# A change to a kernel

A Trainium2 kernel in Tile for eight cores. Each change is traced through the code before it is run; then its result is given, and at the end why.

## The inputs

From the reference program:

~~~python
D_MODEL = 1024
BATCH = 1
SEQ = 256
DEPTH = 2
GRID_W = 64
CTX_LEN = 256
EPS = 1e-6
GLA_HEADS = 4
GLA_DV = D_MODEL // 2 // GLA_HEADS
GLA_DK = GLA_DV // 2
GLA_RANK = 16
GLA_NORMALIZER = 16.0
GLA_CHUNK = 64
CONV_CH = D_MODEL // 2
CONV_WIDTH = 31
ATT_HEAD_DIM = 128
ATT_HEADS = D_MODEL // ATT_HEAD_DIM
ATT_KV_HEADS = max(1, ATT_HEADS // 4)
ATT_BLOCK = 128
ROPE_THETA = 10000.0
MOE_GROUPS = 4
MOE_EXPERTS_PER_GROUP = 4
MOE_EXPERTS = MOE_GROUPS * MOE_EXPERTS_PER_GROUP
MOE_TOP_K = 2
MOE_HIDDEN = D_MODEL // 2
N_EVEN = (DEPTH + 1) // 2
N_ODD = DEPTH // 2
EVEN_SPLITS = [GLA_HEADS * GLA_DK, GLA_HEADS * GLA_DK, GLA_HEADS * GLA_DV, GLA_HEADS * GLA_DV,
               GLA_RANK, GLA_RANK, CONV_CH, CONV_CH]
EVEN_IN = int(sum(EVEN_SPLITS))
EVEN_MIX = GLA_HEADS * GLA_DV + CONV_CH
ODD_IN = (ATT_HEADS + 2 * ATT_KV_HEADS) * ATT_HEAD_DIM
ODD_MIX = ATT_HEADS * ATT_HEAD_DIM
kernel_name = "hybrid_gla_conv_gqa_hmoe_dit"
~~~

The reference program's inputs, by name, type and shape, before any split over the cores:

~~~text
x: bfloat16 [1, 256, 1024]
c: bfloat16 [1, 1024]
ctx: bfloat16 [1, 256, 1024]
c_ctx: bfloat16 [1024]
ada_w: bfloat16 [2, 1024, 6144]
ada_b: bfloat16 [2, 6144]
even_w_in: bfloat16 [1, 1024, 2592]
even_dec_w_f: bfloat16 [1, 16, 256]
even_dec_b_f: bfloat16 [1, 256]
even_dec_w_b: bfloat16 [1, 16, 256]
even_dec_b_b: bfloat16 [1, 256]
even_gla_norm_g: bfloat16 [1, 128]
even_conv_w: bfloat16 [1, 31, 1, 512]
even_conv_b: bfloat16 [1, 512]
even_conv_norm_g: bfloat16 [1, 512]
even_conv_norm_b: bfloat16 [1, 512]
even_w_out: bfloat16 [1, 1024, 1024]
odd_w_in: bfloat16 [1, 1024, 1536]
odd_q_norm_g: bfloat16 [1, 128]
odd_k_norm_g: bfloat16 [1, 128]
odd_w_out: bfloat16 [1, 1024, 1024]
moe_w_group: bfloat16 [2, 1024, 4]
moe_b_group: bfloat16 [2, 4]
moe_w_router: bfloat16 [2, 1024, 4, 4]
moe_b_router: bfloat16 [2, 4, 4]
moe_w_gate: bfloat16 [2, 16, 1024, 512]
moe_w_up: bfloat16 [2, 16, 1024, 512]
moe_w_down: bfloat16 [2, 16, 512, 1024]
final_norm_g: bfloat16 [1024]
~~~

## The kernel

This version passes the check below. Parts that the changes do not touch are left out, as marked.

~~~python
from concourse import mybir
import concourse.bass as bass
import numpy as np
from contextlib import ExitStack
import ml_dtypes
G = [list(range(8))]
A = mybir.AluOpType
F = mybir.ActivationFunctionType
X = mybir.AxisListType.X
bf = mybir.dt.bfloat16
f32 = mybir.dt.float32
hf = mybir.dt.float16
ALL = ("core_a", "core_b", "hbm")
HD = ("core_a", "core_b")
EPS = 1e-6
def dump(nc, name, ap):
    pass
def input_shard_spec():
    return {
        "c": (None, ALL),
        "c_ctx": (ALL,),
        "ada_w": (None, ALL, None),
# ... lines 23 to 34 left out
    ident = np.eye(128)
# ... lines 36 to 53 left out
def rope_table():
    t = np.arange(256)
    inv = 10000.0 ** (-np.arange(32) / 32.0)
    ang = np.concatenate([(t // 64)[:, None] * inv, (t % 64)[:, None] * inv], axis=1)
    cos2 = np.repeat(np.cos(ang), 2, axis=1)
    s = np.sin(ang)
    sin2 = np.stack([-s, s], axis=-1).reshape(256, 128)
    return np.concatenate([cos2, sin2], axis=1).astype(np.float32)
def kernel(tc, ins, outs):
    nc = tc.nc
    V, S, P, T = nc.vector, nc.scalar, nc.gpsimd, nc.tensor
# ... lines 65 to 67 left out
    with tc.sbuf_pool(name="sb", bufs=1) as sb, tc.psum_pool(name="ps", bufs=1) as psp, ExitStack() as stack:
        early = stack.enter_context(tc.sbuf_pool(name="early", bufs=1))
        cur = [early]
        def st(shape, dt=bf, name=None):
            return cur[0].tile(shape, dt, name=name)
        def pt_(shape, dt=bf, name=None):
            return sb.tile(shape, dt, name=name)
        def ps32(name="p"):
            return psp.tile([128, 512], f32, name=name, tag="bank", bufs=8)
        def psbf(name="pt", dt=bf):
            return psp.tile([128, 1024], dt, name=name, tag="bank", bufs=8)
        last = {"act": None, "table": None}
        def after(inst, dep, kind=mybir.DependencyClass.NoSync):
            tc.add_manual_dep(inst.ins, dep.ins.name, mybir.DependencyInfo(kind, mybir.DependencyReason.DATA), reason="order")
        def table(name):
            i = S.preload_act_table_set(name)
            if last["act"] is not None:
                after(i, last["act"])
            last["table"] = i
        def act(o, i, f, **kw):
            r = S.activation(o, i, f, **kw)
            if last["table"] is not None:
                after(r, last["table"])
            last["act"] = r
            return r
# ... lines 93 to 97 left out
        wd = pt_([128, 2, 4, 1024], name="wd")
        adaw = (ada0[:], wd[:].rearrange("p e f n -> p (e f n)")[:, 0:6144])
        xin = st([128, 4, 1024], name="xin")
# ... lines 101 to 112 left out
        ident = cst[:, 0:128]
# ... lines 114 to 127 left out
        def wsl(dst, start, n, eng):
            eng.dma_start(out=dst, in_=win[:, bass.ds(start, n)].rearrange("(k p) n -> p k n", p=128))
# ... lines 130 to 132 left out
        P.dma_start(out=dwb[0:16, 0:64], in_=ins["even_dec_w_f"][0])
        P.dma_start(out=dwb[16:32, 64:128], in_=ins["even_dec_w_b"][0])
        decb = st([1, 128], name="decb")
        P.dma_start(out=decb[:, 0:64], in_=ins["even_dec_b_f"][:, :])
        P.dma_start(out=decb[:, 64:128], in_=ins["even_dec_b_b"][:, :])
# ... lines 138 to 144 left out
        depth = [2]
        def big(o, i, behind=None):
            d = nc.sync.dma_start(out=o, in_=i)
            if len(bulk) >= depth[0]:
                after(d, bulk[-depth[0]], mybir.DependencyClass.Sync)
            if behind is not None:
                after(d, behind, mybir.DependencyClass.Sync)
            bulk.append(d)
# ... lines 153 to 167 left out
        for h in range(2):
            for j in range(2):
                big(wout[:, h, 2 * j:2 * j + 2], ins["even_w_out"][0].rearrange("(h q j) n -> q h j n", h=2, j=4)[:, h, 2 * j:2 * j + 2])
        rw = pt_([128, 2, 8, 20], name="rw")
        rb = pt_([1, 2, 20], name="rb")
        for l in range(2):
            nc.sync.dma_start(out=rw[:, l, :, 0:4], in_=ins["moe_w_group"][l].rearrange("(k p) n -> p k n", p=128))
            nc.sync.dma_start(out=rw[:, l, :, 4:20], in_=ins["moe_w_router"][l].rearrange("(k p) g e -> p k (g e)", p=128))
        nc.sync.dma_start(out=rb[0:1, :, 0:4], in_=ins["moe_b_group"][:, :].unsqueeze(0))
        nc.sync.dma_start(out=rb[0:1, :, 4:20], in_=ins["moe_b_router"][:, :, :].rearrange("l g e -> l (g e)").unsqueeze(0))
        def down_weights(l, wd):
            for h in range(2):
                for e in range(2):
                    big(wd[:, e, 2 * h:2 * h + 2], ins["moe_w_down"][l, e].rearrange("(k p) n -> p k n", p=128)[:, 2 * h:2 * h + 2])
        def moe_weights(l, mk, tiles=None):
            wg, wu = tiles or (mk([128, 2, 8, 512], name=n_ + "%d" % l) for n_ in ("wg", "wu"))
            for e in range(2):
                for h in range(2):
                    ks = slice(4 * h, 4 * h + 4)
                    big(wg[:, e, ks], ins["moe_w_gate"][l, e].rearrange("(k p) n -> p k n", p=128)[:, ks])
                    big(wu[:, e, ks], ins["moe_w_up"][l, e].rearrange("(k p) n -> p k n", p=128)[:, ks])
            return wg, wu
        mw0 = moe_weights(0, pt_)
        owin = pt_([128, 8, 1536], name="owin")
        for k in range(8):
            big(owin[:, k], ins["odd_w_in"][0, 128 * k:128 * k + 128, :])
        ropet = nc.inline_tensor(rope_table(), name="ropet")
        rope = pt_([128, 256], f32, name="rope")
        V.memset(rope[64:96, 0:128], 1.0)
        V.memset(rope[64:96, 128:256], 0.0)
        for j in (0, 1, 3):
            nc.sync.dma_start(out=rope[32 * j:32 * j + 32, :], in_=ropet[bass.ds(pid * 32, 32), :])
        gqk0 = pt_([128, 128], name="gqk0")
        nc.sync.dma_start(out=gqk0[0:64, :], in_=ins["odd_q_norm_g"][:, :].broadcast_to([64, 128]))
        nc.sync.dma_start(out=gqk0[64:128, :], in_=ins["odd_k_norm_g"][:, :].broadcast_to([64, 128]))
        iot = pt_([128, 64], f32, name="iot")
        iotd = nc.inline_tensor(np.tile(np.arange(64, dtype=np.float32) - 1000.0, (128, 1)), name="iotd")
        nc.sync.dma_start(out=iot[:], in_=iotd[:, :])
        wup = pt_([128, 256], name="wup")
        V.memset(wup[:], 0.0)
        eps = pt_([128, 1], f32, name="eps")
        V.memset(eps[:], EPS)
        onef = pt_([1, 128], f32, name="onef")
        V.memset(onef[:], 1.0)
        identh = pt_([128, 128], hf, name="identh")
        V.tensor_copy(identh[:], ident)
        def tt(o, a, b, op, eng=None):
            return (eng or V).tensor_tensor(o, a, b, op)
        def rstd_from(dst, src, scale):
            act(dst, src, F.Ln, scale=scale, bias=eps[0:dst.shape[0], :])
            act(dst, dst, F.Exp, scale=-0.5)
        def log_sigmoid(o, i, tmp):
            act(tmp, i, F.Abs)
            act(tmp, tmp, F.Exp, scale=-1.0)
            act(tmp, tmp, F.Ln, bias=1.0)
            return V.scalar_tensor_tensor(o, i, 0.0, tmp, A.min, A.subtract)
        def sigmoid(o, i):
            log_sigmoid(o, i, o)
            act(o, o, F.Exp)
        def collective(dst, srcs, kind, pat, dsts=None, **kw):
            with tc.collective(replica_groups=G, shared_outs=[dst], sems=1) as cc:
                (r,) = cc.sems
                inc = 0
                for d, s_ in zip(dsts or [dst], srcs):
                    inc += cc.remote_dma_broadcast_einops(d, s_, remote_sem=r, **{kind: pat}, **kw)
                cc.wait_inc(r, inc, acquire=[dst])
        def warm(n, behind=None):
            p = ps32()
            for i in range(n):
                m = T.matmul(p[:, 0:256], lhsT=wup[:, 0:128], rhs=wup[:], start=True, stop=True)
                if behind is not None and i == 0:
                    after(m, behind)
            return m
        th = st([128, 2], f32, name="th")
        act(th[:], c_sb[:], F.Exp, scale=-1.0)
        sc_ = st([128, 2], hf, name="silc")
# ... lines 244 to 247 left out
        adab = vrT[:]
        def adabias():
            pv = psbf()
            T.transpose(pv[:, 0:96], vr[:], ident[0:96, 0:96])
            V.tensor_copy(vrT[:], pv[:, 0:96])
# ... lines 253 to 327 left out
        def chan(w):
            pp = ps32()
            for k in range(8):
                mi = T.matmul(pp[0:64, 0:256], lhsT=wrc[:, k, w, :], rhs=h0[:, k, 0:256], start=(k == 0), stop=(k == 7))
                if w == 2 and k == 0:
                    after(mi, taps)
                T.matmul(pp[64:128, 0:256], lhsT=wrc[:, k, w, :], rhs=h0[:, k, 256:512], start=(k == 0), stop=(k == 7))
            return pp
# ... lines 336 to 339 left out
        pk = ps32()
        for k in range(8):
            T.matmul(pk[:], lhsT=wk[:, k, :], rhs=h0[:, k, :], start=(k == 0), stop=(k == 7))
        pq = ps32()
        for k in range(8):
            T.matmul(pq[:], lhsT=wq[:, k, :], rhs=h0[:, k, :], start=(k == 0), stop=(k == 7))
        zf = zsb[:].rearrange("p t f -> p (t f)")
        az = st([128, 512], f32, name="az")
        la = st([128, 4, 128], hf, name="la")
        after(log_sigmoid(la[:].rearrange("p t f -> p (t f)"), zf, az[:]), dgl)
        pA = ps32()
        for t in range(4):
            T.matmul(pA[0:64, 128 * t:128 * t + 128], lhsT=la[:, t, 0:64], rhs=mskf, start=True, stop=True)
            T.matmul(pA[64:128, 128 * t:128 * t + 128], lhsT=la[:, t, 64:128], rhs=mskb, start=True, stop=True)
        pL = ps32()
        for t in range(4):
            T.matmul(pL[0:64, 0:8], lhsT=la[:, t, 0:64], rhs=sel[:, t, 0, :], start=(t == 0), stop=(t == 3))
            T.matmul(pL[64:128, 0:8], lhsT=la[:, t, 64:128], rhs=sel[:, t, 1, :], start=(t == 0), stop=(t == 3))
        for t in range(4):
            T.matmul(pL[0:64, 8:16], lhsT=la[:, t, 0:64], rhs=prv[:, t, 0, :], start=(t == 0), stop=(t == 3))
            T.matmul(pL[64:128, 8:16], lhsT=la[:, t, 64:128], rhs=prv[:, t, 1, :], start=(t == 0), stop=(t == 3))
        Ep = st([128, 512], f32, name="Ep")
        En = st([128, 512], f32, name="En")
        eL = st([128, 16], f32, name="eL")
        act(Ep[:], pA[:], F.Exp, scale=1.0 / 16)
        act(En[:], pA[:], F.Exp, scale=-1.0 / 16)
        act(eL[:], pL[:, 0:16], F.Exp, scale=1.0 / 16)
        sg = st([128, 256], f32, name="sg")
        u = st([128, 286], hf, name="u")
        P.memset(u[:, 0:15], 0.0)
        P.memset(u[:, 271:286], 0.0)
        sigmoid(sg[:], pcg[:, 0:256])
        tt(u[:, 15:271], pca[:, 0:256], sg[:], A.mult)
        kt = st([128, 512], name="kt")
        qt = st([128, 512], name="qt")
        tt(kt[:], pk[:], En[:], A.mult)
        V.scalar_tensor_tensor(qt[:], pq[:], 0.125, Ep[:], A.mult, A.mult)
        qs = st([128, 8, 64], name="qs")
        C8 = [128, 8, 64]
        pr_ = chan(0)
        rsil = st([128, 256], f32, name="rsil")
        rg = st([128, 8, 32], hf, name="rg")
        sigmoid(rsil[:], pr_[:, 0:256])
        tt(rg[:].rearrange("p s t -> p (s t)"), pr_[:, 0:256], rsil[:], A.mult)
        pc = ps32()
        for t in range(31):
            T.matmul(pc[:, 0:256], lhsT=diag[:, t, :], rhs=u[:, t:t + 256], start=(t == 0), stop=(t == 30))
        cv = st([128, 8, 32], hf, name="cv")
        act(cv[:].rearrange("p s t -> p (s t)"), pc[:, 0:256], F.Identity, bias=convb)
        dump(nc, "cv", cv[:])
        dump(nc, "rg", rg[:])
        pmm = ps32()
        for j_ in range(80):
            l_, q_ = (j_ + 16) // 48, (j_ + 16) % 48
            T.matmul(pmm[:, 2 * j_:2 * j_ + 2], lhsT=adaw[l_][:, 128 * q_:128 * q_ + 128], rhs=sc_[:], start=True, stop=True)
        msm = st([128, 160], f32, name="msm")
        V.tensor_copy(msm[:], pmm[:, 0:160])
        down_weights(0, wd)
        xT = pt_([128, 8, 64], f32, name="xT")
        pt = psbf()
        for k in range(8):
            T.transpose(pt[:, 64 * k:64 * k + 64], xo[:, 128 * k:128 * k + 128], ident[0:64, 0:64])
        xtc = S.copy(xT[:].rearrange("p k t -> p (k t)"), pt[:, 0:512])
        patf, patb = ps32(), ps32()
        for t in range(4):
            c = slice(128 * t, 128 * t + 128)
            T.matmul(patf[:, c], lhsT=kt[0:64, c], rhs=qt[0:64, c], start=True, stop=True)
            T.matmul(patb[:, c], lhsT=kt[64:128, c], rhs=qt[64:128, c], start=True, stop=True)
        atf = st([128, 4, 128], hf, name="atf")
        atb = st([128, 4, 128], hf, name="atb")
# ... lines 410 to 440 left out
        for s_ in range(7):
            S.copy(Ss[0:64, s_ + 1, :], Ts[0:64, s_, :])
            S.copy(Ss[64:128, bo[s_ + 1], :], Ts[64:128, s_, :])
            if s_ < 6:
                V.scalar_tensor_tensor(Ts[:, s_ + 1, :], Ts[:, s_, :], eL[:, s_:s_ + 1], Us[:, s_ + 1, :], A.mult, A.add)
        tt(qs[:], qt[:].rearrange("p (c t) -> p c t", c=8), eL[:, 8:16].unsqueeze(2).broadcast_to(C8), A.mult)
        po = ps32()
        for r in range(2):
            rr = slice(64 * r, 64 * r + 64)
            for i in range(2):
                t = 2 * r + i
                c = slice(128 * i, 128 * i + 128)
                T.matmul(po[rr, c], lhsT=vt[:, t, :], rhs=atf[:, t, :], start=True, stop=False)
                T.matmul(po[rr, c], lhsT=vt[:, t, :], rhs=atb[:, t, :], start=False, stop=False)
                for h in range(2):
                    ch = 2 * t + h
                    T.matmul(po[rr, 128 * i + 64 * h:128 * i + 64 * h + 64], lhsT=Ss[:, ch, :], rhs=qs[:, ch, :],
                             start=False, stop=(h == 1))
        osb = st([128, 8, 32], hf, name="osb")
        V.tensor_copy(osb[:].rearrange("p s t -> p (s t)"), po[:, 0:256])
        dump(nc, "osb", osb[:])
        mg = st([128, 8, 160], f32, name="mg")
        rgo, cvo, oo = (pt_([128, 4, 64], hf, name=n_) for n_ in ("rgo", "cvo", "oo"))
        with tc.collective(replica_groups=G, shared_outs=[mg[:], rgo[:], cvo[:], oo[:]], sems=4) as cc:
            incs = []
            for q_, (d_, src) in enumerate(((cvo, cv), (rgo, rg), (mg, msm), (oo, osb))):
                if d_ is mg:
                    incs.append(cc.remote_dma_broadcast_einops(mg[:], msm[:], remote_sem=cc.sems[q_], repeat="R p f -> S p R f"))
                    continue
                incs.append(sum(cc.remote_dma_broadcast_einops(d_[:, :, 32 * h:32 * h + 32], src[64 * h:64 * h + 64], remote_sem=cc.sems[q_],
                                rearrange="R (p j) S f -> S (R p) j f", sizes={"j": 4}, strict_dest=False) for h in range(2)))
            for q_, d_ in enumerate((cvo, rgo, mg, oo)):
                cc.wait_inc(cc.sems[q_], incs[q_], acquire=[d_[:]])
        mm = pt_([128, 80, 2], f32, name="mm")
        V.tensor_reduce(mm[:].rearrange("p n c -> p (n c)"), mg[:].rearrange("p r f -> p f r"), X, A.add)
        tt(mm[:], mm[:], adab[:, 16:96].unsqueeze(2).broadcast_to([128, 80, 2]), A.add)
        for q in (2, 5, 8):
            V.tensor_scalar(mm[:, 8 * q:8 * q + 8, :], mm[:, 8 * q:8 * q + 8, :], 1.0, None, A.add)
        g1, sh2, sc2, g2, sh1b, sc1b, g1b, sh2b, sc2b, g2b = (mm[:, 8 * i:8 * i + 8, :] for i in range(10))
        dump(nc, "oo", oo[:])
        def bc32(a):
            return a.unsqueeze(3).broadcast_to([128, a.shape[1], a.shape[2], 32])
        def v4d(a):
            return a.rearrange("p k (c t) -> p k c t", t=32)
        def shift_rows(sh, l, name):
            n = 32 * sh.shape[2]
            sb_ = pt_([128, 8, n], f32, name=name + "sb")
            P.tensor_copy(v4d(sb_[:]), bc32(sh))
            rwf = pt_([128, 8, 20], f32, name=name + "rw")
            P.tensor_copy(rwf[:], rw[:, l])
            rbf = pt_([1, 20], f32, name=name + "rb")
            P.tensor_copy(rbf[:], rb[:, l, :])
            pl = ps32()
            for k in range(8):
                T.matmul(pl[0:n, 0:20], lhsT=sb_[:, k, :], rhs=rwf[:, k, :], start=(k == 0), stop=False)
            T.matmul(pl[0:n, 0:20], lhsT=onef[:, 0:n], rhs=rbf[:], start=False, stop=True)
            base = pt_([n, 20], f32, name=name + "base")
            V.tensor_copy(base[:], pl[0:n, 0:20])
            return sb_, rwf, base
        v4f = pt_([128, 3, 4], f32, name="v4f")
        after(S.copy(v4f[:], v4[:]), xtc)
        glag, cng, cnb = v4f[:, 0, :], v4f[:, 1, :], v4f[:, 2, :]
        N4 = [128, 4, 64]
        mix = pt_([128, 2, 4, 64], hf, name="mix")
        csq = st(N4, name="csq")
        tt(csq[:], cvo[:], cvo[:], A.mult)
        pcs = ps32()
        for j in range(4):
            T.matmul(pcs[:, 0:64], lhsT=ones, rhs=cvo[:, j, :], start=(j == 0), stop=(j == 3))
        for j in range(4):
            T.matmul(pcs[:, 64:128], lhsT=ones, rhs=csq[:, j, :], start=(j == 0), stop=(j == 3))
        mu = st([128, 64], f32, name="mu")
        V.tensor_scalar(mu[:], pcs[:, 0:64], 1.0 / 512, None, A.mult)
        mu2 = st([128, 64], f32, name="mu2")
        tt(mu2[:], mu[:], mu[:], A.mult)
        var = st([128, 64], f32, name="var")
        V.scalar_tensor_tensor(var[:], pcs[:, 64:128], 1.0 / 512, mu2[:], A.mult, A.subtract)
        rstd_from(var[:], var[:], 1.0)
        t2 = st(N4, f32, name="t2")
        tt(t2[:], cvo[:], mu[:].unsqueeze(1).broadcast_to(N4), A.subtract)
        tt(t2[:], t2[:], var[:].unsqueeze(1).broadcast_to(N4), A.mult)
        for j in range(4):
            V.tensor_scalar(t2[:, j, :], t2[:, j, :], cng[:, j:j + 1], cnb[:, j:j + 1], A.mult, A.add)
        t3 = st(N4, f32, name="t3")
        sigmoid(t3[:], t2[:])
        tt(mix[:, 1], t2[:], t3[:], A.mult)
        rgg = st(N4, f32, name="rgg")
        tt(rgg[:], rgo[:], glag.unsqueeze(2).broadcast_to(N4), A.mult)
        osq = st(N4, name="osq")
        tt(osq[:], oo[:], oo[:], A.mult)
        pss = ps32()
        for j in range(4):
            T.matmul(pss[:, 0:64], lhsT=b32, rhs=osq[:, j, :], start=(j == 0), stop=(j == 3))
        ors = st([128, 64], f32, name="ors")
        rstd_from(ors[:], pss[:, 0:64], 1.0 / 128)
        t1 = st(N4, f32, name="t1")
        tt(t1[:], oo[:], rgg[:], A.mult)
        tt(mix[:, 0], t1[:], ors[:].unsqueeze(1).broadcast_to(N4), A.mult)
        pouts = []
        for q in range(2):
            pouts.append((4 * q, 4 * q + 4, ps32()))
        for m_ in (1, 0):
            for k0, _, pout in pouts:
                for d in range(4):
                    for i in range(4):
                        T.matmul(pout[:, 64 * d:64 * d + 64], lhsT=wout[:, m_, i, 128 * (k0 + d):128 * (k0 + d) + 128], rhs=mix[:, m_, i, :],
                                 start=(m_ == 1 and d == 0 and i == 0), stop=(m_ == 0 and i == 3), skip_group_check=True)
        pouts = [(a_, b_, p_[:, 0:256]) for a_, b_, p_ in pouts]
        sr0 = shift_rows(sh2, 0, "s0")
        pfn = psbf()
        T.transpose(pfn[:, 0:8], fn8[:], ident[0:8, 0:8])
        fng = pt_([128, 8], f32, name="fng")[:]
        V.tensor_copy(fng, pfn[:, 0:8])
        def add_mod(xold, parts, g, sc, name):
            n = xold.shape[2]
            xn_ = pt_([128, 8, n], f32, name=name + "x")
            am = pt_([128, 8, n], f32, name=name + "a")
            sq = pt_([128, 8, n], bf, name=name + "q")
            for k0, k1, y in parts:
                ks = slice(k0, k1)
                tt(v4d(xn_[:, ks]), y.rearrange("p (k c t) -> p k c t", k=k1 - k0, t=32), bc32(g[:, ks]), A.mult)
                tt(xn_[:, ks], xn_[:, ks], xold[:, ks], A.add)
                act(sq[:, ks], xn_[:, ks], F.Square)
            for k0, k1, y in parts:
                ks = slice(k0, k1)
                if sc is not None:
                    tt(v4d(am[:, ks]), v4d(xn_[:, ks]), bc32(sc[:, ks]), A.mult)
                else:
                    tt(am[:, ks], xn_[:, ks], fng[:, ks].unsqueeze(2).broadcast_to([128, k1 - k0, n]), A.mult)
            pm = ps32()
            for k in range(8):
                T.matmul(pm[:, 0:n], lhsT=ones, rhs=sq[:, k, :], start=(k == 0), stop=(k == 7))
            r = pt_([128, n], f32, name=name + "r")
            rstd_from(r[:], pm[:, 0:n], 1.0 / 1024)
            return xn_, am, sq, r
        def modulated(am, r, sh, dt, name):
            n = am.shape[2]
            o = st([128, 8, n], dt, name=name)
            for q in range(2):
                ks = slice(4 * q, 4 * q + 4)
                tt(am[:, ks], am[:, ks], r[:].unsqueeze(1).broadcast_to([128, 4, n]), A.mult)
                if len(sh.shape) == 3 and sh.shape[2] == n:
                    tt(o[:, ks], am[:, ks], sh[:, ks], A.add)
                else:
                    tt(v4d(o[:, ks]), v4d(am[:, ks]), bc32(sh[:, ks]), A.add)
            return o
        def moe(am, sq, r, shr, mw, name, late_loads=None):
            shb, rwf, base = shr
            wg, wu = mw
            n = am.shape[2]
            J = n // 16
            sm = lambda shp, nm, dt=f32: st([n] + shp, dt, name=name + nm)
            pl = ps32()
            for k in range(8):
                T.matmul(pl[0:n, 32:33], lhsT=sq[:, k, :], rhs=ones[:, 0:1], start=(k == 0), stop=(k == 7))
            for k in range(8):
                T.matmul(pl[0:n, 0:20], lhsT=am[:, k, :], rhs=rwf[:, k, :], start=(k == 0), stop=(k == 7))
            am2 = st([128, 8, n], hf, name=name + "am2")
            hb = st([128, 8, n], name=name + "hb")
            hr = st([n, 1024], name=name + "hr")
            for q in range(2):
                ks = slice(4 * q, 4 * q + 4)
                tt(am2[:, ks], am[:, ks], r[:].unsqueeze(1).broadcast_to([128, 4, n]), A.mult)
                tt(hb[:, ks], am2[:, ks], shb[:, ks], A.add)
                pth = psbf()
                for k in range(4):
                    T.transpose(pth[0:n, 128 * k:128 * k + 128], hb[:, 4 * q + k, :], ident)
                (V.tensor_copy if q else S.copy)(hr[:, 512 * q:512 * q + 512], pth[0:n, 0:512])
            rt = sm([1], "rt")
            rstd_from(rt[:], pl[0:n, 32:33], 1.0 / 1024)
            lg = sm([20], "lg")
            V.scalar_tensor_tensor(lg[:], pl[0:n, 0:20], rt[:], base[:], A.mult, A.add)
            gm = sm([1], "gm")
            V.tensor_reduce(gm[:], lg[:, 0:4], X, A.max)
            ge, gs = sm([4], "ge"), sm([1], "gs")
            V.tensor_scalar(ge[:], lg[:, 0:4], gm[:], None, A.subtract)
            act(ge[:], ge[:], F.Exp, accum_out=gs[:])
            pen = sm([4], "pen")
            V.tensor_scalar(pen[:], lg[:, 0:4], gm[:], 1e30, A.is_lt, A.mult)
# ... lines 620 to 627 left out
            den, w12 = sm([1], "den"), sm([2], "w12")
            V.scalar_tensor_tensor(den[:], d21[:], 1.0, gs[:], A.add, A.mult)
            V.reciprocal(w12[:, 0:1], den[:])
            tt(w12[:, 1:2], w12[:, 0:1], d21[:], A.mult)
            c1, c2, c3 = sm([16], "c1"), sm([16], "c2"), sm([16], "c3")
            V.tensor_scalar(c1[:], elf, top[:, 0:1], w12[:, 0:1], A.is_equal, A.mult)
            V.tensor_scalar(c3[:], elf, top[:, 1:2], w12[:, 1:2], A.is_equal, A.mult)
            tt(c2[:], c1[:], c3[:], A.add)
            hall = st([128, J, 1024], name=name + "ha")
            call = st([128, J, 2], f32, name=name + "ca")
            with tc.collective(replica_groups=G, shared_outs=[hall[:], call[:]], sems=2) as cc:
                ra, rb_ = cc.sems
                i1 = cc.remote_dma_broadcast_einops(hall[:], hr[:], remote_sem=ra, repeat="R (j p) f -> S (R p) j f", sizes={"j": J}, strict_dest=False)
                i2 = cc.remote_dma_broadcast_einops(call[:], c2[:].rearrange("p (s e) -> p s e", s=8), remote_sem=rb_,
                                                    rearrange="R (j p) S e -> S (R p) j e", sizes={"j": J}, strict_dest=False)
                cc.wait_inc(ra, i1, acquire=[hall[:]])
                cc.wait_inc(rb_, i2, acquire=[call[:]])
            msk = st([128, J, 2], name=name + "mk")
            landed = V.tensor_scalar(msk[:], call[:], 0.0, None, A.is_gt)
            if late_loads is not None:
                late_loads(landed)
            wts = st([128, J, 2], hf, name=name + "wt")
            V.tensor_copy(wts[:], call[:])
            prk = ps32()
            T.matmul(prk[:, 0:2 * J], lhsT=rkm, rhs=msk[:].rearrange("p j e -> p (j e)"), start=True, stop=True)
            rk = st([128, J, 2], f32, name=name + "rk")
            V.tensor_copy(rk[:].rearrange("p j e -> p (j e)"), prk[:, 0:2 * J])
            pj = st([128, J, 2, 64], name=name + "pj")
            PS = [128, J, 2, 64]
            tt(pj[:], iot[:].unsqueeze(1).unsqueeze(1).broadcast_to(PS), rk[:].unsqueeze(3).broadcast_to(PS), A.is_equal)
            table("silu_and_others")
            xg = st([128, 8, 2, J, 64], name=name + "xg")
# ... lines 660 to 679 left out
            NS = J * 64
            hT = st([128, 2, 4, NS], name=name + "hT")
            for e in range(2):
                for f in range(4):
# ... lines 684 to 687 left out
                    sg_ = cur[0].tile([128, NS], f32, name=name + "sg", tag="sg" + name, bufs=2)
# ... lines 689 to 693 left out
            for j in range(J):
                for h in range(2):
# ... lines 696 to 699 left out
                    if h:
                        V.tensor_scalar(ysl[:, j, 512:1024], py[:], ws[:, j:j + 1], None, A.mult)
                    else:
                        S.mul(ysl[:, j, 0:512], py[:], ws[:, j:j + 1])
            ysv = ys[:].rearrange("p s k (j t) -> p k s j t", j=J)
            c = 0
            for j in range(J):
                for q in range(2):
                    pz = ps32()
                    for k in range(4):
                        T.matmul(pz[:, 128 * k:128 * k + 128], lhsT=ysl[:, j, 512 * q + 128 * k:512 * q + 128 * k + 128], rhs=pjT[:, j, :], start=True, stop=True)
                    src = pz[:].rearrange("p (k s t) -> p k s t", k=4, s=8)
                    if c % 2:
                        V.tensor_copy(ysv[:, 4 * q:4 * q + 4, :, j, :], src)
                    else:
                        S.copy(ysv[:, 4 * q:4 * q + 4, :, j, :], src)
                    c += 1
            yr = st([128, 8, 8, n], name=name + "yr")
            collective(yr[:], [ys[:]], "rearrange", "R p S k f -> S p R k f")
            parts = []
            for q in range(2):
                pys = ps32()
                for r_ in range(8):
                    T.matmul(pys[:, 0:4 * n], lhsT=ident, rhs=yr[:, r_, 4 * q:4 * q + 4].rearrange("p k f -> p (k f)"), start=(r_ == 0), stop=(r_ == 7))
                parts.append((4 * q, 4 * q + 4, pys[:, 0:4 * n]))
            return parts
        x1, am1, sq1, r1 = add_mod(xT[:], pouts, g1, sc2, "x1")
        dump(nc, "x1", x1[:])
        stack.close()
        late = stack.enter_context(tc.sbuf_pool(name="late", bufs=1, reuse_waits="tile"))
        cur[0] = late
        owout = wout[:].rearrange("p a b n -> p (a b) n")
        mw1 = [st([128, 2, 8, 512], name="wg1"), st([128, 2, 8, 512], name="wu1")]
        def loads1(landed):
            depth[0] = 1
            for k in range(0, 8, 2):
                big(owout[:, k:k + 2], ins["odd_w_out"][0].rearrange("(k p) n -> p k n", p=128)[:, k:k + 2], behind=landed if k == 0 else None)
            moe_weights(1, None, mw1)
        def scoped(nm, fn):
            with tc.sbuf_pool(name=nm, bufs=1, reuse_waits="tile") as p:
                cur[0] = p
                r = fn()
            cur[0] = late
            return r
        def moe0():
            parts = moe(am1, sq1, r1, sr0, mw0, "e", late_loads=loads1)
            return add_mod(x1[:], parts, g2, sc1b, "x2")
        x2, am2_, sq2, r2 = scoped("moe0", moe0)
        down_weights(1, wd)
        dump(nc, "x2", x2[:])
        lat = slice(1, 2)
        sr1 = shift_rows(sh2b[:, :, lat], 1, "s1")
        def attention():
            h1 = modulated(am2_, r2, sh1b, hf, "h1")
            pab = [ps32(), ps32()]
            for q in range(2):
                for k in range(8):
                    for c, toks, col in ((0, slice(32, 64), 0), (32, slice(32, 64), 512), (64, slice(0, 32), 1024), (96, slice(32, 64), 1024)):
                        T.matmul(pab[q][c:c + 32, 0:256], lhsT=h1[:, k, toks], rhs=owin[:, k, col + 256 * q:col + 256 * q + 256], start=(k == 0), stop=(k == 7), tile_position=(0, c))
            gqk = st([128, 128], f32, name="gqk")
            P.tensor_scalar(gqk[0:64], gqk0[0:64], 128 ** -0.5, None, A.mult)
# ... lines 761 to 803 left out
            with tc.collective(replica_groups=G, shared_outs=[vall[:], kall[:]], sems=2) as cc:
                ra, rb_ = cc.sems
                i2 = cc.remote_dma_broadcast_einops(kall[:], kT[:], remote_sem=rb_, repeat="R p k f -> S p R k f")
                i1 = cc.remote_dma_broadcast_einops(vall[:], vsend[64:128], remote_sem=ra, repeat="R (j p) f -> S (R p) j f", sizes={"j": 4}, strict_dest=False)
                cc.wait_inc(rb_, i2, acquire=[kall[:]])
                cc.wait_inc(ra, i1, acquire=[vall[:]])
            oT = st([128, 8, 32], hf, name="oT")
# ... lines 811 to 836 left out
            for q in range(2):
                po_ = ps32()
                for d in range(4):
                    for i in range(8):
                        T.matmul(po_[:, 32 * d:32 * d + 32], lhsT=owout[:, i, 512 * q + 128 * d:512 * q + 128 * d + 128], rhs=oT[:, i, :], start=(i == 0), stop=(i == 7))
                parts.append((4 * q, 4 * q + 4, po_[:, 0:128]))
            return add_mod(x2[:, :, 32:64], parts, g1b[:, :, lat], sc2b[:, :, lat], "x3")
        x3, am3, sq3, r3 = scoped("att", attention)
        dump(nc, "x3", x3[:])
        def moe1():
            parts = moe(am3, sq3, r3, sr1, mw1, "f")
            x4, am4, sq4, r4 = add_mod(x3[:], parts, g2b[:, :, lat], None, "x4")
            fb = st([128, 8, 32], name="fb")
            fo = st([32, 1024], name="fo")
            for q in range(2):
                ks = slice(4 * q, 4 * q + 4)
                tt(fb[:, ks], am4[:, ks], r4[:].unsqueeze(1).broadcast_to([128, 4, 32]), A.mult)
                pf = psbf()
                for k in range(4):
                    T.transpose(pf[0:32, 128 * k:128 * k + 128], fb[:, 4 * q + k, :], ident)
                (V.tensor_copy if q else S.copy)(fo[:, 512 * q:512 * q + 512], pf[0:32, 0:512])
            fall = st([32, 8, 1024], name="fall")
            collective(fall[:], [fo[:]], "repeat", "R p f -> S p R f")
# ... lines 860 to 862 left out
~~~

## The check

Each version is built for the chip and then run in the instruction-level simulator with its race detector on. The run must end, and the outputs must be finite and agree with the reference within bounds. A version can fail by a data race, a semaphore race, a deadlock, NaN or inf, wrong values, a read of memory that it has not written, or a refusal by the build. The simulator fills memory that was never written with NaN and refuses most reads of bytes that still belong to an earlier tile. Tile gives a tile its slot at its first write; tiles of one tag take their slots in the order in which the code first writes them, while other ready work may be reordered; a deadlock over slots is found when the kernel is built.

## Change 1, to the kernel above

~~~diff
--- before.py
+++ after.py
@@ -175,10 +175,10 @@
             nc.sync.dma_start(out=rw[:, l, :, 4:20], in_=ins["moe_w_router"][l].rearrange("(k p) g e -> p k (g e)", p=128))
         nc.sync.dma_start(out=rb[0:1, :, 0:4], in_=ins["moe_b_group"][:, :].unsqueeze(0))
         nc.sync.dma_start(out=rb[0:1, :, 4:20], in_=ins["moe_b_router"][:, :, :].rearrange("l g e -> l (g e)").unsqueeze(0))
-        def down_weights(l, wd):
+        def down_weights(l, wd, behind=None):
             for h in range(2):
                 for e in range(2):
-                    big(wd[:, e, 2 * h:2 * h + 2], ins["moe_w_down"][l, e].rearrange("(k p) n -> p k n", p=128)[:, 2 * h:2 * h + 2])
+                    big(wd[:, e, 2 * h:2 * h + 2], ins["moe_w_down"][l, e].rearrange("(k p) n -> p k n", p=128)[:, 2 * h:2 * h + 2], behind=None if h else behind)
         def moe_weights(l, mk, tiles=None):
             wg, wu = tiles or (mk([128, 2, 8, 512], name=n_ + "%d" % l) for n_ in ("wg", "wu"))
             for e in range(2):
@@ -189,8 +189,6 @@
             return wg, wu
         mw0 = moe_weights(0, pt_)
         owin = pt_([128, 8, 1536], name="owin")
-        for k in range(8):
-            big(owin[:, k], ins["odd_w_in"][0, 128 * k:128 * k + 128, :])
         ropet = nc.inline_tensor(rope_table(), name="ropet")
         rope = pt_([128, 256], f32, name="rope")
         V.memset(rope[64:96, 0:128], 1.0)
@@ -358,11 +356,10 @@
         for t in range(4):
             T.matmul(pL[0:64, 8:16], lhsT=la[:, t, 0:64], rhs=prv[:, t, 0, :], start=(t == 0), stop=(t == 3))
             T.matmul(pL[64:128, 8:16], lhsT=la[:, t, 64:128], rhs=prv[:, t, 1, :], start=(t == 0), stop=(t == 3))
-        Ep = st([128, 512], f32, name="Ep")
-        En = st([128, 512], f32, name="En")
+        Ep, En = xin[:, 0].bitcast(f32), xin[:, 1].bitcast(f32)
         eL = st([128, 16], f32, name="eL")
-        act(Ep[:], pA[:], F.Exp, scale=1.0 / 16)
-        act(En[:], pA[:], F.Exp, scale=-1.0 / 16)
+        act(Ep, pA[:], F.Exp, scale=1.0 / 16)
+        act(En, pA[:], F.Exp, scale=-1.0 / 16)
         act(eL[:], pL[:, 0:16], F.Exp, scale=1.0 / 16)
         sg = st([128, 256], f32, name="sg")
         u = st([128, 286], hf, name="u")
@@ -372,8 +369,8 @@
         tt(u[:, 15:271], pca[:, 0:256], sg[:], A.mult)
         kt = st([128, 512], name="kt")
         qt = st([128, 512], name="qt")
-        tt(kt[:], pk[:], En[:], A.mult)
-        V.scalar_tensor_tensor(qt[:], pq[:], 0.125, Ep[:], A.mult, A.mult)
+        tt(kt[:], pk[:], En, A.mult)
+        V.scalar_tensor_tensor(qt[:], pq[:], 0.125, Ep, A.mult, A.mult)
         qs = st([128, 8, 64], name="qs")
         C8 = [128, 8, 64]
         pr_ = chan(0)
@@ -388,13 +385,6 @@
         act(cv[:].rearrange("p s t -> p (s t)"), pc[:, 0:256], F.Identity, bias=convb)
         dump(nc, "cv", cv[:])
         dump(nc, "rg", rg[:])
-        pmm = ps32()
-        for j_ in range(80):
-            l_, q_ = (j_ + 16) // 48, (j_ + 16) % 48
-            T.matmul(pmm[:, 2 * j_:2 * j_ + 2], lhsT=adaw[l_][:, 128 * q_:128 * q_ + 128], rhs=sc_[:], start=True, stop=True)
-        msm = st([128, 160], f32, name="msm")
-        V.tensor_copy(msm[:], pmm[:, 0:160])
-        down_weights(0, wd)
         xT = pt_([128, 8, 64], f32, name="xT")
         pt = psbf()
         for k in range(8):
@@ -456,6 +446,13 @@
                     ch = 2 * t + h
                     T.matmul(po[rr, 128 * i + 64 * h:128 * i + 64 * h + 64], lhsT=Ss[:, ch, :], rhs=qs[:, ch, :],
                              start=False, stop=(h == 1))
+        pmm = ps32()
+        for j_ in range(80):
+            l_, q_ = (j_ + 16) // 48, (j_ + 16) % 48
+            T.matmul(pmm[:, 2 * j_:2 * j_ + 2], lhsT=adaw[l_][:, 128 * q_:128 * q_ + 128], rhs=sc_[:], start=True, stop=True)
+        msm = st([128, 160], f32, name="msm")
+        V.tensor_copy(msm[:], pmm[:, 0:160])
+        down_weights(0, wd)
         osb = st([128, 8, 32], hf, name="osb")
         V.tensor_copy(osb[:].rearrange("p s t -> p (s t)"), po[:, 0:256])
         dump(nc, "osb", osb[:])
@@ -471,12 +468,6 @@
                                 rearrange="R (p j) S f -> S (R p) j f", sizes={"j": 4}, strict_dest=False) for h in range(2)))
             for q_, d_ in enumerate((cvo, rgo, mg, oo)):
                 cc.wait_inc(cc.sems[q_], incs[q_], acquire=[d_[:]])
-        mm = pt_([128, 80, 2], f32, name="mm")
-        V.tensor_reduce(mm[:].rearrange("p n c -> p (n c)"), mg[:].rearrange("p r f -> p f r"), X, A.add)
-        tt(mm[:], mm[:], adab[:, 16:96].unsqueeze(2).broadcast_to([128, 80, 2]), A.add)
-        for q in (2, 5, 8):
-            V.tensor_scalar(mm[:, 8 * q:8 * q + 8, :], mm[:, 8 * q:8 * q + 8, :], 1.0, None, A.add)
-        g1, sh2, sc2, g2, sh1b, sc1b, g1b, sh2b, sc2b, g2b = (mm[:, 8 * i:8 * i + 8, :] for i in range(10))
         dump(nc, "oo", oo[:])
         def bc32(a):
             return a.unsqueeze(3).broadcast_to([128, a.shape[1], a.shape[2], 32])
@@ -484,19 +475,19 @@
             return a.rearrange("p k (c t) -> p k c t", t=32)
         def shift_rows(sh, l, name):
             n = 32 * sh.shape[2]
-            sb_ = pt_([128, 8, n], f32, name=name + "sb")
-            P.tensor_copy(v4d(sb_[:]), bc32(sh))
             rwf = pt_([128, 8, 20], f32, name=name + "rw")
             P.tensor_copy(rwf[:], rw[:, l])
             rbf = pt_([1, 20], f32, name=name + "rb")
             P.tensor_copy(rbf[:], rb[:, l, :])
             pl = ps32()
             for k in range(8):
-                T.matmul(pl[0:n, 0:20], lhsT=sb_[:, k, :], rhs=rwf[:, k, :], start=(k == 0), stop=False)
+                T.matmul(pl[0:n, 0:20], lhsT=bc32(sh)[:, k], rhs=rwf[:, k, :], start=(k == 0), stop=False)
             T.matmul(pl[0:n, 0:20], lhsT=onef[:, 0:n], rhs=rbf[:], start=False, stop=True)
             base = pt_([n, 20], f32, name=name + "base")
             V.tensor_copy(base[:], pl[0:n, 0:20])
-            return sb_, rwf, base
+            sh16 = pt_([128, 8, n], bf, name=name + "sh")
+            P.tensor_copy(v4d(sh16[:]), bc32(sh))
+            return sh16, rwf, base
         v4f = pt_([128, 3, 4], f32, name="v4f")
         after(S.copy(v4f[:], v4[:]), xtc)
         glag, cng, cnb = v4f[:, 0, :], v4f[:, 1, :], v4f[:, 2, :]
@@ -509,33 +500,49 @@
             T.matmul(pcs[:, 0:64], lhsT=ones, rhs=cvo[:, j, :], start=(j == 0), stop=(j == 3))
         for j in range(4):
             T.matmul(pcs[:, 64:128], lhsT=ones, rhs=csq[:, j, :], start=(j == 0), stop=(j == 3))
-        mu = st([128, 64], f32, name="mu")
+        warm(14)
+        mu = st([128, 64], hf, name="mu")
         V.tensor_scalar(mu[:], pcs[:, 0:64], 1.0 / 512, None, A.mult)
         mu2 = st([128, 64], f32, name="mu2")
         tt(mu2[:], mu[:], mu[:], A.mult)
         var = st([128, 64], f32, name="var")
         V.scalar_tensor_tensor(var[:], pcs[:, 64:128], 1.0 / 512, mu2[:], A.mult, A.subtract)
-        rstd_from(var[:], var[:], 1.0)
-        t2 = st(N4, f32, name="t2")
+        lrs = st([128, 64], hf, name="lrs")
+        act(var[:], var[:], F.Ln, bias=eps[:])
+        act(lrs[:], var[:], F.Exp, scale=-0.5)
+        t2 = st(N4, hf, name="t2")
+        t2c = st(N4, hf, name="t2c")
         tt(t2[:], cvo[:], mu[:].unsqueeze(1).broadcast_to(N4), A.subtract)
-        tt(t2[:], t2[:], var[:].unsqueeze(1).broadcast_to(N4), A.mult)
+        tt(t2[:], t2[:], lrs[:].unsqueeze(1).broadcast_to(N4), A.mult)
         for j in range(4):
             V.tensor_scalar(t2[:, j, :], t2[:, j, :], cng[:, j:j + 1], cnb[:, j:j + 1], A.mult, A.add)
+        V.tensor_scalar(t2c[:], t2[:], -40.0, None, A.max)
         t3 = st(N4, f32, name="t3")
-        sigmoid(t3[:], t2[:])
-        tt(mix[:, 1], t2[:], t3[:], A.mult)
-        rgg = st(N4, f32, name="rgg")
+        t4 = st(N4, hf, name="t4")
+        act(t3[:], t2c[:], F.Exp, scale=-1.0)
+        act(t3[:], t3[:], F.Ln, bias=1.0)
+        act(t4[:], t3[:], F.Exp, scale=-1.0)
+        tt(mix[:, 1], t2[:], t4[:], A.mult)
+        rgg = st(N4, hf, name="rgg")
         tt(rgg[:], rgo[:], glag.unsqueeze(2).broadcast_to(N4), A.mult)
         osq = st(N4, name="osq")
         tt(osq[:], oo[:], oo[:], A.mult)
         pss = ps32()
         for j in range(4):
             T.matmul(pss[:, 0:64], lhsT=b32, rhs=osq[:, j, :], start=(j == 0), stop=(j == 3))
-        ors = st([128, 64], f32, name="ors")
-        rstd_from(ors[:], pss[:, 0:64], 1.0 / 128)
-        t1 = st(N4, f32, name="t1")
+        ors = st([128, 64], hf, name="ors")
+        orl = st([128, 64], f32, name="orl")
+        act(orl[:], pss[:, 0:64], F.Ln, scale=1.0 / 128, bias=eps[:])
+        act(ors[:], orl[:], F.Exp, scale=-0.5)
+        t1 = st(N4, hf, name="t1")
         tt(t1[:], oo[:], rgg[:], A.mult)
         tt(mix[:, 0], t1[:], ors[:].unsqueeze(1).broadcast_to(N4), A.mult)
+        mm = pt_([128, 80, 2], f32, name="mm")
+        V.tensor_reduce(mm[:].rearrange("p n c -> p (n c)"), mg[:].rearrange("p r f -> p f r"), X, A.add)
+        tt(mm[:], mm[:], adab[:, 16:96].unsqueeze(2).broadcast_to([128, 80, 2]), A.add)
+        for q in (2, 5, 8):
+            V.tensor_scalar(mm[:, 8 * q:8 * q + 8, :], mm[:, 8 * q:8 * q + 8, :], 1.0, None, A.add)
+        g1, sh2, sc2, g2, sh1b, sc1b, g1b, sh2b, sc2b, g2b = (mm[:, 8 * i:8 * i + 8, :] for i in range(10))
         pouts = []
         for q in range(2):
             pouts.append((4 * q, 4 * q + 4, ps32()))
@@ -555,6 +562,7 @@
             n = xold.shape[2]
             xn_ = pt_([128, 8, n], f32, name=name + "x")
             am = pt_([128, 8, n], f32, name=name + "a")
+            amb = pt_([128, 8, n], bf, name=name + "ab")
             sq = pt_([128, 8, n], bf, name=name + "q")
             for k0, k1, y in parts:
                 ks = slice(k0, k1)
@@ -565,14 +573,18 @@
                 ks = slice(k0, k1)
                 if sc is not None:
                     tt(v4d(am[:, ks]), v4d(xn_[:, ks]), bc32(sc[:, ks]), A.mult)
+                    S.copy(amb[:, ks], am[:, ks])
                 else:
                     tt(am[:, ks], xn_[:, ks], fng[:, ks].unsqueeze(2).broadcast_to([128, k1 - k0, n]), A.mult)
             pm = ps32()
             for k in range(8):
                 T.matmul(pm[:, 0:n], lhsT=ones, rhs=sq[:, k, :], start=(k == 0), stop=(k == 7))
             r = pt_([128, n], f32, name=name + "r")
-            rstd_from(r[:], pm[:, 0:n], 1.0 / 1024)
-            return xn_, am, sq, r
+            rb_ = pt_([128, n], bf, name=name + "rb")
+            act(r[:], pm[:, 0:n], F.Ln, scale=1.0 / 1024, bias=eps[:])
+            act(rb_[:], r[:], F.Exp, scale=-0.5)
+            act(r[:], r[:], F.Exp, scale=-0.5)
+            return xn_, am, sq, (r, amb, rb_)
         def modulated(am, r, sh, dt, name):
             n = am.shape[2]
             o = st([128, 8, n], dt, name=name)
@@ -584,8 +596,9 @@
                 else:
                     tt(v4d(o[:, ks]), v4d(am[:, ks]), bc32(sh[:, ks]), A.add)
             return o
+        summed = [None]
         def moe(am, sq, r, shr, mw, name, late_loads=None):
-            shb, rwf, base = shr
+            shh, rwf, base = shr
             wg, wu = mw
             n = am.shape[2]
             J = n // 16
@@ -595,13 +608,13 @@
                 T.matmul(pl[0:n, 32:33], lhsT=sq[:, k, :], rhs=ones[:, 0:1], start=(k == 0), stop=(k == 7))
             for k in range(8):
                 T.matmul(pl[0:n, 0:20], lhsT=am[:, k, :], rhs=rwf[:, k, :], start=(k == 0), stop=(k == 7))
-            am2 = st([128, 8, n], hf, name=name + "am2")
+            am2 = st([128, 8, n], bf, name=name + "am2")
             hb = st([128, 8, n], name=name + "hb")
             hr = st([n, 1024], name=name + "hr")
             for q in range(2):
                 ks = slice(4 * q, 4 * q + 4)
-                tt(am2[:, ks], am[:, ks], r[:].unsqueeze(1).broadcast_to([128, 4, n]), A.mult)
-                tt(hb[:, ks], am2[:, ks], shb[:, ks], A.add)
+                tt(am2[:, ks], r[1][:, ks], r[2][:].unsqueeze(1).broadcast_to([128, 4, n]), A.mult)
+                tt(hb[:, ks], am2[:, ks], shh[:, ks], A.add)
                 pth = psbf()
                 for k in range(4):
                     T.transpose(pth[0:n, 128 * k:128 * k + 128], hb[:, 4 * q + k, :], ident)
@@ -642,6 +655,7 @@
                                                     rearrange="R (j p) S e -> S (R p) j e", sizes={"j": J}, strict_dest=False)
                 cc.wait_inc(ra, i1, acquire=[hall[:]])
                 cc.wait_inc(rb_, i2, acquire=[call[:]])
+            warm(26 if n == 64 else 16)
             msk = st([128, J, 2], name=name + "mk")
             landed = V.tensor_scalar(msk[:], call[:], 0.0, None, A.is_gt)
             if late_loads is not None:
@@ -714,13 +728,14 @@
                     else:
                         S.copy(ysv[:, 4 * q:4 * q + 4, :, j, :], src)
                     c += 1
+            warm(20)
             yr = st([128, 8, 8, n], name=name + "yr")
             collective(yr[:], [ys[:]], "rearrange", "R p S k f -> S p R k f")
             parts = []
             for q in range(2):
                 pys = ps32()
                 for r_ in range(8):
-                    T.matmul(pys[:, 0:4 * n], lhsT=ident, rhs=yr[:, r_, 4 * q:4 * q + 4].rearrange("p k f -> p (k f)"), start=(r_ == 0), stop=(r_ == 7))
+                    summed[0] = T.matmul(pys[:, 0:4 * n], lhsT=ident, rhs=yr[:, r_, 4 * q:4 * q + 4].rearrange("p k f -> p (k f)"), start=(r_ == 0), stop=(r_ == 7))
                 parts.append((4 * q, 4 * q + 4, pys[:, 0:4 * n]))
             return parts
         x1, am1, sq1, r1 = add_mod(xT[:], pouts, g1, sc2, "x1")
@@ -731,9 +746,10 @@
         owout = wout[:].rearrange("p a b n -> p (a b) n")
         mw1 = [st([128, 2, 8, 512], name="wg1"), st([128, 2, 8, 512], name="wu1")]
         def loads1(landed):
-            depth[0] = 1
             for k in range(0, 8, 2):
-                big(owout[:, k:k + 2], ins["odd_w_out"][0].rearrange("(k p) n -> p k n", p=128)[:, k:k + 2], behind=landed if k == 0 else None)
+                big(owin[:, k:k + 2], ins["odd_w_in"][0].rearrange("(k p) n -> p k n", p=128)[:, k:k + 2], behind=landed if k < 4 else None)
+            for k in range(0, 8, 2):
+                big(owout[:, k:k + 2], ins["odd_w_out"][0].rearrange("(k p) n -> p k n", p=128)[:, k:k + 2])
             moe_weights(1, None, mw1)
         def scoped(nm, fn):
             with tc.sbuf_pool(name=nm, bufs=1, reuse_waits="tile") as p:
@@ -745,12 +761,12 @@
             parts = moe(am1, sq1, r1, sr0, mw0, "e", late_loads=loads1)
             return add_mod(x1[:], parts, g2, sc1b, "x2")
         x2, am2_, sq2, r2 = scoped("moe0", moe0)
-        down_weights(1, wd)
+        down_weights(1, wd, summed[0])
         dump(nc, "x2", x2[:])
         lat = slice(1, 2)
         sr1 = shift_rows(sh2b[:, :, lat], 1, "s1")
         def attention():
-            h1 = modulated(am2_, r2, sh1b, hf, "h1")
+            h1 = modulated(am2_, r2[0], sh1b, hf, "h1")
             pab = [ps32(), ps32()]
             for q in range(2):
                 for k in range(8):
@@ -850,7 +866,7 @@
             fo = st([32, 1024], name="fo")
             for q in range(2):
                 ks = slice(4 * q, 4 * q + 4)
-                tt(fb[:, ks], am4[:, ks], r4[:].unsqueeze(1).broadcast_to([128, 4, 32]), A.mult)
+                tt(fb[:, ks], am4[:, ks], r4[0][:].unsqueeze(1).broadcast_to([128, 4, 32]), A.mult)
                 pf = psbf()
                 for k in range(4):
                     T.transpose(pf[0:32, 128 * k:128 * k + 128], fb[:, 4 * q + k, :], ident)
~~~

### Trace

1. Hunks in order.
 - `down_weights` gains `behind`, applied only for h=0.
 - The eight early `owin` loads go.
 - `Ep`, `En` become fp32 views of `xin[:, 0]` and `xin[:, 1]`.
 - `pmm`, `msm` and `down_weights(0, wd)` move behind the `po` matmuls.
 - `mm` and its ten slices move to just before `pouts`.
 - `shift_rows` feeds TensorE `bc32(sh)[:, k]` and returns a bf16 `sh16`.
 - The conv norm, gate and GLA norm use hf tiles, a clamp `t2c` and new `lrs`, `t4`, `orl`.
 - `add_mod` adds `amb`, `rb_` and returns a tuple.
 - `moe` reads `r[1]`, `r[2]`, `shh`; `am2` becomes bf16.
 - `warm(14)`, `warm(26)`/`warm(16)` and `warm(20)` each take a "bank" tile.
 - `summed[0]` records matmuls; `loads1` now loads `owin` and keeps depth 2; callers use `r2[0]`, `r4[0]`.

2. `down_weights(l, wd, behind)`. Loop trips are (h,e) = (0,0), (0,1), (1,0), (1,1); the first two carry `behind`, the last two pass None. With depth 2, trip three waits on `bulk[-2]`, trip one, and trip four on trip two, so all are held. For l=0, `behind` is None and `big` tests it.

3. `owin`. Who writes it before `pab[q]` reads `owin[:, k, ...]`? `loads1` covers k = 0, 2, 4, 6 in pairs, slices 0:2 to 6:8, so all eight rows. `rearrange("(k p) n -> p k n", p=128)[:, k:k+2]` gives [128,2,1536], and row k holds source rows 128k to 128k+127, as before. `loads1` is called inside `moe0`, ahead of `attention`, so the read-after-write is tracked.

4. Can these loads block the chip? k=0 and k=2 wait on `landed`, k=4 on k=0. `landed` needs `call`, which needs no `owin`. The later `owout` writes overlay `wout`, whose readers are the `pouts` matmuls, long before. `down_weights(1, wd, summed[0])` waits on the last q=1, r_=7 matmul of moe0; that needs `yr` and not `wd`'s new contents. The two moe calls overwrite `summed[0]`, but it is read between them. No cycle appears.

5. `Ep`, `En`. `xin` is [128,4,1024] bf16; `xin[:, 0]` is 2048 bytes per partition, exactly 512 fp32. The two views are disjoint, bytes 0 to 2047 and 2048 to 4095. Does a later step still want the input? Every printed line after this point uses `h0`, `xo`, `kt`, `qt`, not `xin`; `xo` has 64 partitions (`ident[0:64, 0:64]`) and is a separate name, whose definition is left out. Earlier reads of `xin` in program order are WAR edges in Tile. The users `tt(kt[:], pk[:], En, ...)` and the `qt` line have one PSUM input and one SBUF input each, within the rule that VectorE takes at most one tensor from PSUM.

6. `pmm` behind `po`. Trips: j_=0 gives l_=0, q_=16; j_=31 gives q_=47; j_=32 gives l_=1, q_=0; j_=79 gives l_=1, q_=47, column 6016:6144. `adaw[1]` is the `wd` view, so `down_weights(0, wd)` must follow these reads: it stands after them and is tracked. Columns 2j_ to 2j_+1 each get `start=True`; the bits cleared for neighbours do no harm, since the Trainium skill's PSUM page says `first_mm` clears bits and not data, and nothing accumulates there. `po` sits in another bank.

7. Bank slots, eight in all. Could `po` wait on a later tile? Its reader is `osb`, needing only `po`. `pmm` is read by `msm`. Further on the first-write order is `pcs`, warm, `pss`, `pout0`, `pout1`, `pl`, `pfn`, `pm`: eight tiles, of which `pout0` and `pout1` are held until `add_mod`. Their reader needs `g1` from `mm`, which needs `mg` and `adab`, no newer bank. In moe, the warm tile precedes `prk` and has no reader, so it frees after its last matmul; `warm(20)` precedes the two `pys`. Slots close without a cycle.

8. `mm` move. `mg` is written by `cc.wait_inc(..., acquire=[d_[:]])`, which is unmoved. First uses of the slices are `shift_rows(sh2, ...)` and `add_mod(..., g1, sc2, ...)`, both after the new place. `mg` lives in `early`, and its reduce is before `stack.close()`.

9. `lhsT=bc32(sh)[:, k]`. For s0, `sh` is [128,8,2], so the slice is [128,2,32] with steps 1 and 0: 64 columns, matching n=64. For s1 it is [128,1,32], 32 columns. Both operands are fp32, dim 0 is the partition, and order (c t) equals the former `v4d` layout. Legal in dims by the skill's operand form of start address plus step/count pairs. Whether the builder insists on a two-dimensional stationary view is not visible here. `sh16` is written on Pool through `v4d` with the same values and read only in `hb`.

10. Numbers in the mix. `mu` in hf feeds both `mu2` and the subtraction; the variance error is second order. `lrs` is at most 1000 by EPS 1e-6, within hf. Does the gate overflow? With `t2c` at least -40, Exp gives 2.4e17, Ln about 40, Exp(-40) underflows to 0 in hf, and t2·0 is 0, finite. At large positive t2, Exp gives 0, Ln(1)=0 and `t4`=1. `ors` is likewise bounded by 1000. `t1` is a product of two moderate hf values.

11. ScalarE tables: the new calls are Exp, Ln and copies; one set holds exp and ln, per the skill's ScalarE page, and copy is filler in every set. The `act` wrapper keeps the Exp and Ln calls after the last `table`. The `Exp` into `rb_` precedes the in-place `Exp` on `r`, so both read the logarithm.

12. `amb`. For x1, x2, x3, `sc` is given, so `S.copy` fills 0:4 and 4:8. For x4 `sc` is None and `amb` is never written; is it read? `moe1` uses only `r4[0]`, so no NaN is fetched. Moe e reads the x1 pair, moe f the x3 pair. Routing still uses fp32 `am`, `rwf`, `base`, so expert choice is unaffected; `hb` takes a few bf16 roundings, about 2^-9 each.

13. Space: `sb` grows by 3456 - 1536 = 1920 bytes, while `early` loses 4096 for Ep/En alone. The late total cannot be formed from the printed lines.

14. Unprinted parts of `moe` and `attention` are not guessed at. No printed fault is found. The riskiest new access is TensorE reading the zero-step `bc32(sh)[:, k]`, closed by its column count equal to `pl[0:n, ...]`; next is the reuse of `xin`, closed by no later printed reader. The forecast is a pass, with residual doubt on builder rules and late space.

Verdict before the run: it passes the check (chance of passing: 78 in 100).

### Result

The version was refused by the build.

~~~text
AssertionError: matmul: the stationary operand (lhsT) lowers to [[160, 128], [1, 2], [0, 32]], which must be a [K, M] pattern with exactly one free dimension (got 3 dims including the partition dim); slice or rearrange lhsT so its free dims merge (the compiler back end: "RHS AP can only have one free dimension")
~~~

## Trying a fix

The build refuses the stationary operand of the shift matmul, `lhsT=bc32(sh)[:, k]`, a line that change 1 put in place of the dense `sb_[:, k, :]`. `mm` has 80 * 2 = 160 fp32 per partition, hence `[160, 128]`. For `sh2` the slice keeps two values with step 1, `[1, 2]`, each repeated 32 times, `[0, 32]`. A two-value step and a zero step cannot merge into one free dimension. Step 9 counted 64 columns correctly but left this builder rule open. The repair must give each matmul one free dimension. Taking one `c` at a time leaves `[0, 32]` and sends it to PSUM rows 32c to 32c+31. This keeps the change's purpose, no fp32 expansion; restoring `sb_` would undo it. No other printed `lhsT` uses `bc32`.

~~~diff
--- before.py
+++ after.py
@@ -481,7 +481,9 @@
             P.tensor_copy(rbf[:], rb[:, l, :])
             pl = ps32()
-            for k in range(8):
-                T.matmul(pl[0:n, 0:20], lhsT=bc32(sh)[:, k], rhs=rwf[:, k, :], start=(k == 0), stop=False)
-            T.matmul(pl[0:n, 0:20], lhsT=onef[:, 0:n], rhs=rbf[:], start=False, stop=True)
+            for c in range(sh.shape[2]):
+                rows = slice(32 * c, 32 * c + 32)
+                for k in range(8):
+                    T.matmul(pl[rows, 0:20], lhsT=bc32(sh)[:, k, c], rhs=rwf[:, k, :], start=(k == 0), stop=False, tile_position=(0, 32 * c))
+                T.matmul(pl[rows, 0:20], lhsT=onef[:, 0:32], rhs=rbf[:], start=False, stop=True, tile_position=(0, 32 * c))
             base = pt_([n, 20], f32, name=name + "base")
             V.tensor_copy(base[:], pl[0:n, 0:20])
~~~

Each stationary slice is now 128 partitions by 32 columns with a single zero step. Two groups of nine matmuls fill rows 0 to 63 for s0, one group fills rows 0 to 31 for s1. The groups lie in separate quadrants, so one group's start cannot disturb the other's sums. No SBUF is added. Remaining risks are a refusal of the zero step or of the one-row bias at column 32, and a hidden space or ordering fault; a pass is more likely. Chance of passing: 73 in 100.

The patched version passed the check.

The run confirms that splitting by `c` clears the refusal and that the whole version passes; it was not run on a chip. The patch cures the fault for the check and adds no ordering. It keeps the change's saving of the fp32 copy, at the price of eighteen matmuls in place of nine for `sr0`. "restoring `sb_` would undo it" holds for that hunk only. The try's "Each stationary slice is now 128 partitions by 32 columns with a single zero step" holds for the `bc32(sh)` slices; the bias slice `onef[:, 0:32]` is one partition by 32 columns with step 1. The explicit `tile_position` was not tested alone. The printed code shows no other place to mend.

## Why change 1 failed

The rule that decides the case comes from the message: a stationary operand must lower to a [K, M] pattern with exactly one free dimension. Before the change, `P.tensor_copy(v4d(sb_[:]), bc32(sh))` wrote the broadcast into a contiguous tile, and `sb_[:, k, :]` had one free run of n elements.

On a chip. The build refuses this version, so no program exists and nothing reaches a chip.

The trace in hindsight. Step 9 went wrong. It computed the right view, "[128,2,32] with steps 1 and 0", then called it "Legal in dims by the skill's operand form of start address plus step/count pairs". That form describes operands in general and does not prove that a view with two free dimensions may be stationary. The step left that question open, yet the final step named this access the riskiest and closed it by its column count. The printed code gave a hint: the old version built `sb_` first, and the other printed `lhsT` operands each have one free run. The residual doubt on builder rules was right and should have stayed on this access.

Step 7's list from `pcs` to `pm` is right for that stretch, but in moe the step names only the warm tiles, `prk` and the two `pys`; it passes over `pl`, the `pth` tiles, `py` and `pz`, so its slot count was not complete. No run shows a fault there.

Step 8 says that `mg` is written by `cc.wait_inc`. The cores' broadcasts write it; `cc.wait_inc` only declares the count, for which this core's later accesses of `mg` wait. The conclusion of the step is not changed by this.

Step 10 calls the variance error from the hf `mu` second order. The code subtracts the square of the rounded mean from the mean square, so a rounding error d of `mu` enters as about 2·mu·d, which is first order. The bound of 1000 on `lrs` needs a `var` that is not below zero, which this difference does not guarantee. The patched version keeps these lines and passed, so its outputs stay within the check's bounds.

Step 12 says that expert choice is unaffected because routing uses fp32 `am`, `rwf` and `base`. That does not follow: `am` is fp32, but its values carry the new rounding of `mix` and, in the second moe, of the first moe's `hb`, so a near tie could fall the other way.

To carry over. When a change feeds a broadcast or otherwise multi-dimensional view straight to a matmul as `lhsT` instead of copying it into a tile first, write out the view's step and count pairs and check that the free dimensions of `lhsT` merge into one; a matching column count does not show this.
